# A change to a kernel

A Trainium2 kernel in raw Bass. Each change is traced through the code before it is run; then its result is given, and at the end why.

## The inputs

From the reference program:

~~~python
D_MODEL = 1024
BATCH = 1
SEQ = 256
DEPTH = 1
PLE_DIM = 256
D_FF = 2816
FFN_RES_WEIGHT = 0.5
NORM_EPS = 1e-6
Q_BLOCK = 128
MLA_HEADS = 8
MLA_NOPE = 64
MLA_ROPE = 32
MLA_QK = MLA_NOPE + MLA_ROPE
MLA_V = 64
Q_LORA = 384
KV_LORA = 256
ROPE_BASE = 10000.0
SB_HEADS = 8
SB_HEAD_DIM = 64
SB_WIDTH = SB_HEADS * SB_HEAD_DIM
MLA_WIDTH = MLA_HEADS * MLA_V
COL_CQ = Q_LORA
COL_CKV = KV_LORA
COL_KROPE = MLA_ROPE
COL_SB = 3 * SB_WIDTH
COL_GATES = 2 * D_MODEL
IN_COLS = COL_CQ + COL_CKV + COL_KROPE + COL_SB + COL_GATES
SPLITS = list(np.cumsum([COL_CQ, COL_CKV, COL_KROPE, COL_SB])[:])
DEPTH_2 = 2
N_A_LAYERS = DEPTH_2 // 2
N_B_LAYERS = DEPTH_2 - N_A_LAYERS
N_HEADS = 16
HEAD_DIM = 64
N_KV_GROUPS = 4
HEADS_PER_GROUP = N_HEADS // N_KV_GROUPS
D_FF_2 = 4 * D_MODEL
CONV_WIDTH = 3
CMP_BLOCK = 32
CMP_STRIDE = 16
SEL_BLOCK = 64
SEL_TOP_N = 16
WINDOW = 512
PHI_HIDDEN = 256
N_BUCKETS = 32
MAX_DISTANCE = 128
EPS = 1e-6
NEG_INF = -1e30
FORCED_SCORE = 1e9
def setup_inputs(seed=0):
    out = dict(first_inputs(seed))
    for name, value in second_inputs(seed + 1).items():
        if name != "x":
            out[name + "_2"] = value
    return out
def setup_inputs(seed=0):
    import zlib
    import numpy as np
    out = dict(_drawn_inputs(seed))
    spreads = {}
    factors = {'ffn1_norm': 5.319,
     'mix_norm': 4.787,
     'q_latent_norm': 8.0,
     'kv_latent_norm': 8.0,
     'q_head_norm': 8.0,
     'k_head_norm': 8.0,
     'ffn2_norm': 16.116,
     'ple_norm': 200.0,
     'kv_norm_2': 10.466,
     'cmp_pe_k_2': 200.0,
     'cmp_pe_v_2': 155.781,
     'rel_bias_2': 9.742,
     'norm_mix_2': 3.404,
     'norm_mlp_2': 8.0,
     'p': 5.334,
     'w_ple_gate': 7.445,
     'w_ple_proj': 5.198}
    for name, (base, spread) in spreads.items():
        noise = np.random.default_rng([zlib.crc32(name.encode()), seed]).standard_normal(out[name].shape)
        drawn = base * np.exp(spread * noise) if base else spread * noise
        out[name] = __import__('jax').numpy.asarray(drawn.astype(out[name].dtype))
    for name, factor in factors.items():
        out[name] = (out[name] * factor).astype(out[name].dtype)
    return out
~~~

## The kernel

This version passes the check below. Parts that the changes do not touch are left out, as marked.

~~~python
from contextlib import ExitStack
import numpy as np
import concourse.bass as bass
from concourse import mybir
F32 = mybir.dt.float32
F32R = mybir.dt.float32r
BF16 = mybir.dt.bfloat16
I32 = mybir.dt.int32
ALU = mybir.AluOpType
ACT = mybir.ActivationFunctionType
AX = mybir.AxisListType
P = 128
S = 256
D = 1024
KT = D // P
# ... lines 16 to 19 left out
RING = 3
CH = 2048
HEADS, NOPE, ROPE = 8, 64, 32
QK = NOPE + ROPE
# ... lines 24 to 36 stand in the diff
    C[_name] = _at
# ... lines 38 to 43 stand in the diff
           ("blk_v", 1), ("o_nsa", 4), ("mlp1", 4)]
PC, NP, _at = {}, {}, 0
for _name, _n in _pieces:
    PC[_name], NP[_name] = _at, _n
    _at += _n
_small = [("ffn1", 8), ("mix", 8), ("c_q", 3), ("c_kv", 2), ("ffn2", 8), ("ple", 8), ("mix0", 8),
          ("mlp0", 8), ("kv", 8), ("mix1", 8), ("mlp1", 8), ("final", 8), ("conv_w", 24),
# ... lines 51 to 58 left out
CN, _at = {}, 0
for _name, _n in _const:
    CN[_name] = _at
    _at += _n
N_CONST = _at
ACC, TURN, SUMS = 0, 4, 7
# ... lines 65 to 85 left out
class Steps:
    def __init__(self, eng, sem):
        self.eng, self.sem, self.n = eng, sem, 0
    def inc(self, ins):
        ins.then_inc(self.sem, 1)
        self.n = self.n + 1
    def wait(self):
        self.eng.wait_ge(self.sem, self.n)
    def done(self, ins):
        self.inc(ins)
        self.wait()
def program(nc, x_t, p_t, positions, weights, small, consts, rel_bias, bias_rows, bias_skew, out):
    with ExitStack() as ctx:
        def sb(name, shape, dt=F32):
            return ctx.enter_context(nc.sbuf_tensor(name, shape, dt))
        def sem(name):
            return ctx.enter_context(nc.semaphore(name))
        bank = ctx.enter_context(nc.psum_tensor("bank", [P, 8, 512], F32))
        raw = sb("raw", [P, RING, CH])
# ... lines 105 to 111 stand in the diff
        x_f, y_f = sb("x_f", [P, KT, S]), sb("y_f", [P, KT, S])
        y_hl = sb("y_hl", [P, KT, 2, S], F32R)
        hidden = nc.alloc_sbuf_tensor_at("hidden", [P, 2 * MF, 2, S], F32R, offset=over)
        second = sb("second", [P, 2, 2, S])
        x_h, x_l = x_hl[:, :, 0, :], x_hl[:, :, 1, :]
        y_h, y_l = y_hl[:, :, 0, :], y_hl[:, :, 1, :]
        sq = sb("sq", [P, KT, S])
        hid_f = sb("hid_f", [P, 2, S])
        t_exp, t_a, t_b, r_sb = sb("t_exp", [P, S]), sb("t_a", [P, S]), sb("t_b", [P, S]), sb("r_sb", [P, S])
        t_ab = sb("t_ab", [P, 2, S])
        r_lat = sb("r_lat", [P, 2, S])
        r_tok = sb("r_tok", [P, 2, 2])
        t_m = sb("t_m", [P, S])
        sv = sb("sv", [P, 2, 512])
        mv = sb("mv", [P, 2, 512])
        par = sb("par", [P, N_SMALL])
        con = sb("con", [P, N_CONST])
        ones = sb("ones", [P, P])
        zeros = sb("zeros", [P, 512], BF16)
        relb = sb("relb", [33, 16])
# ... lines 132 to 138 stand in the diff
        x_in, small_in, con_in, relb_in, pos_in, p_in = (
            sem("x_in"), sem("small_in"), sem("con_in"), sem("relb_in"), sem("pos_in"), sem("p_in"))
        setup = sem("setup")
        sq_ready, ss_ready, ms_ready, r0_ready = sem("sq_ready"), sem("ss_ready"), sem("ms_ready"), sem("r0_ready")
        op_hi, op_lo = sem("op_hi"), sem("op_lo")
        second_out, sig_in = sem("second_out"), sem("sig_in")
        ffn_sig, hid_full, hid_hi, hid_lo = sem("ffn_sig"), sem("hid_full"), sem("hid_hi"), sem("hid_lo")
        acc_ready, h_upd, drained = sem("acc_ready"), sem("h_upd"), sem("drained")
        dve_step, act_step = sem("dve_step"), sem("act_step")
        ab_ready, sum_ready, r_ready, rt_mm, conv_full = (
            sem("ab_ready"), sem("sum_ready"), sem("r_ready"), sem("rt_mm"), sem("conv_full"))
        rope_ang, rope_sin = sem("rope_ang"), sem("rope_sin")
        sv_done, qk_raw, ss_head = sem("sv_done"), sem("qk_raw"), sem("ss_head")
        rq_mm, rq_done = sem("rq_mm"), sem("rq_done")
        r_head, bc_ready, normed, rot_ready, rope_cos, roped = (
            sem("r_head"), sem("bc_ready"), sem("normed"), sem("rot_ready"), sem("rope_cos"), sem("roped"))
        m_scores, m_max, m_exp, m_prob, m_pt, m_ptc, m_pv = (
            sem("m_scores"), sem("m_max"), sem("m_exp"), sem("m_prob"), sem("m_pt"), sem("m_ptc"), sem("m_pv"))
        s_z, s_abs, s_min, s_ln, s_l, s_e, s_x, s_a, s_pv = (
            sem("s_z"), sem("s_abs"), sem("s_min"), sem("s_ln"), sem("s_l"), sem("s_e"), sem("s_x"), sem("s_a"),
            sem("s_pv"))
        merged_done = sem("merged_done")
        ple_sig = sem("ple_sig")
        bias_ready, bias_out, bias_in = sem("bias_ready"), sem("bias_out"), sem("bias_in")
        bias_mm = sem("bias_mm")
        gates_done, ple_raw, g_raw = sem("gates_done"), sem("ple_raw"), sem("g_raw")
        kv_done, blk_ready = sem("kv_done"), sem("blk_ready")
# ... lines 166 to 171 stand in the diff
            sem("n_scores"), sem("n_max"), sem("n_exp"), sem("n_prob"), sem("n_pt"), sem("n_ptc"), sem("n_ptd"),
            sem("n_pv"))
        y_ready, stored = sem("y_ready"), sem("stored")
        def col(name, i=0, n=1):
# ... lines 176 to 178 left out
        ident = cst("ident", P)
        flat = lambda t: t[:, :, :].rearrange("p a b -> p (a b)")
        x_flat, sq_flat, y_flat = flat(x_f), flat(sq), flat(y_f)
        x_hlf = x_hl[:, :, :, :].rearrange("p a b c -> p (a b c)")
        x_hf, x_lf = x_hlf[:, 0:KT * S], x_hlf[:, KT * S:2 * KT * S]
        two = lambda ap: ap.rearrange("p (a b) -> p a b", a=2)
        r_two = r_sb[:, :].rearrange("p (a b) -> p a b", a=1).to_broadcast([P, 2, S])
        m_p = [x_flat[:, 384 * i:384 * i + 384] for i in range(2)]
        m_t = [x_flat[:, 768 + 384 * i:1152 + 384 * i] for i in range(2)]
        s_t1 = x_flat[:, 1536:1920]
        s_t2, s_m, s_lm = (sq_flat[:, 384 * i:384 * i + 384] for i in range(3))
        s_p = [sq_flat[:, 1152 + 384 * i:1536 + 384 * i] for i in range(2)]
        v_cmp = mv[:, 0, 0:64]
        c_stat = mv[:, 1, 160:288].rearrange("p (a q h) -> p a q h", a=4, q=2)
        k_cmp = mv[:, 1, 0:64].rearrange("p (j e n) -> p j e n", j=2, e=2)
# ... lines 194 to 202 stand in the diff
        cos_part = (v_pad[64:96, :, 0:S], t_ab[64:96, :, :])
        z_bank = (1, 3)
        sb_q, sb_k = y_f[:, 0:4, :], y_f[:, 4:8, :]
        gate = gate_or_bias
        lat_raw = heads[:, 0:5, :]
# ... lines 208 to 214 stand in the diff
        block = ctx.enter_context(nc.Block())
        @block.sync
        def _(sp):
            sp.dma_start(h[:, :, :], x_t).then_inc(x_in, 16)
            sp.dma_start(par[:, :], small).then_inc(small_in, 16)
            for c in range(RING):
                sp.dma_start(raw[:, c, :], weights[c]).then_inc(raw_landed[c], 16)
            sp.dma_start(con[:, :], consts).then_inc(con_in, 16)
            sp.dma_start(relb[0:32, :], rel_bias).then_inc(relb_in, 16)
            sp.dma_start(pos_i[64:96, :], positions.partition_broadcast(32)).then_inc(pos_in, 16)
            with sp.Fori(1, N_CHUNKS // RING) as i:
                for j in range(RING):
                    sp.wait_ge(lo_split, RING * i + (j - RING + 1))
# ... lines 228 to 233 left out
        def _(pool):
# ... lines 235 to 240 left out
            def low(stage):
                b = HID[stage]
                for j in range(UPS[stage]):
                    pool.wait_ge(hid_hi, b + j + 1)
                    if stage in ("ffn1", "ffn2"):
                        at, src = slice(j, j + 1), hid_f[:, 0:1, :]
                    else:
                        at, src = slice(2 * j, 2 * j + 2), hid_f[:, :, :]
# ... lines 249 to 269 left out
            pool.dma_start(heads[:, 0:2, :], p_t).then_inc(p_in, 16)
            pool.wait_ge(p_in, 16)
            low("ffn2")
            low("mlp0")
            pool.wait_ge(chunk_used, C["mlp0"] + 2 * MF)
            toeplitz = bass.AP(tensor=bias_skew, offset=P - 1, ap=[[LINE, P], [P * SKEW, G_HEADS], [1, S]])
            pool.dma_start(gate_or_bias[:, :, :], toeplitz).then_inc(bias_in, 16)
# ... lines 277 to 282 stand in the diff
            st = Steps(act, act_step)
            def split(c, s, turn):
                act.wait_ge(raw_landed[s], 16 * turn)
                nc.scalar.activation(w_hi[:, s, :], raw[:, s, :], ACT.Copy).then_inc(hi_split, 1)
            def nxt(c):
                if c + RING < N_CHUNKS:
                    act.wait_ge(chunk_used, c + 1)
                    split(c + RING, c % RING, (c + RING) // RING + 1)
# ... lines 291 to 297 left out
            def hi(dst, src, full_sem=None, full_value=None, free=None):
                if full_sem is not None:
                    act.wait_ge(full_sem, full_value)
                if free is not None:
                    act.wait_ge(chunk_used, free)
                nc.scalar.activation(dst, src, ACT.Copy).then_inc(op_hi, 1)
# ... lines 304 to 428 left out
            def m_front(hd):
                act.wait_ge(m_max, hd + 1)
                for q in range(2):
                    c = slice(0, 128) if q == 0 else slice(128, 384)
                    o = 4 * (hd % 2) + q
                    nc.scalar.activation(m_p[hd % 2][:, c], m_p[hd % 2][:, c], ACT.Exp, scale=q_scale[:, q, hd:hd + 1],
                                         bias=stat[:, 8 + o:9 + o], accum_out=stat[:, 16 + o:17 + o]).then_inc(m_exp, 1)
# ... lines 436 to 501 left out
            c = C["kv_raw"]
            nxt(c)
            for j in range(4):
# ... lines 505 to 551 stand in the diff
            downs("mlp1", "final", None)
        @block.vector
        def _(dve):
            st = Steps(dve, dve_step)
            V = nc.vector
            def split(s, count):
                dve.wait_ge(hi_split, count)
                V.tensor_tensor(w_lo[:, s, :], raw[:, s, :], w_hi[:, s, :].bitcast(F32), ALU.subtract).then_inc(lo_split, 1)
            def nxt(c):
                if c + RING < N_CHUNKS:
                    split(c % RING, c + RING + 1)
# ... lines 563 to 572 left out
            def rsqrt(name, ss, rows=slice(0, P), width=D, r_out=None, last=None):
# ... lines 574 to 579 left out
                ins = V.scalar_tensor_tensor(out=r_out, in0=t_a[rows, :], scalar=1.5, in1=t_exp[rows, :],
# ... lines 581 to 585 left out
            def gained_lo(dst, src, hi_part, name, a, b):
                made[0] += 1
                dve.wait_ge(op_hi, made[0])
                for t in range(a, b):
                    ins = V.scalar_tensor_tensor(out=dst[:, t - a, :], in0=src[:, t - a, :], scalar=col(name, t),
# ... lines 591 to 912 left out
            def conv_turn(i):
                st.n = i * 8 + n
                for j in range(2):
# ... lines 916 to 920 left out
                    for k in range(3):
                        tap = 2 - k
                        w = par[:, bass.ds(i * 2 + (SM["conv_w"] + 8 * tap + j), 1)]
                        src = v_pad[:, j, tap:tap + S]
# ... lines 925 to 954 left out
            for w in range(2):
# ... lines 956 to 961 left out
                for half in range(2):
                    for e in range(2):
                        rows = slice(64 * half, 64 * half + 64)
                        src = t_ab[64 * e:64 * e + 64, :, :].rearrange("p a (n l) -> p l a n", l=16)
                        dst = y_flat[rows, 960 * w:960 * w + 960].rearrange("p (l g n) -> p l g n", l=16, g=4)
                        for t in range(2):
                            ins = V.tensor_tensor(dst[:, :, 2 * t + e, :], src[:, :, t, half:half + NCMP],
# ... lines 969 to 974 left out
            for w in range(2):
                dve.wait_ge(chunk_used, C["k_att"] + w + 1)
                V.tensor_tensor((n_ks, n_kw)[w], two(bank[:, (6, 0)[w], :]), r_two, ALU.mult).then_inc(kv_done, 1)
                nxt(C["k_att"] + w)
            dve.wait_ge(rt_mm, 2)
            st.done(V.tensor_copy(r_tok[:, 0, :], bank[:, SUMS, 0:256:128]))
            for w in range(2):
                dve.wait_ge(chunk_used, C["v_att"] + w + 1)
                for t in range(2):
                    V.tensor_scalar((n_vs, n_vw)[w][:, t, :], bank[:, (1, 2)[w], t * 256:t * 256 + 256],
                                    r_tok[:, 0, t:t + 1], None, ALU.mult).then_inc(kv_done, 1)
# ... lines 986 to 999 stand in the diff
            dve.wait_ge(g_sig, 1)
# ... lines 1001 to 1073 stand in the diff
                        st.done(V.tensor_reduce(by_head(c_sum[:, q, :]), c, AX.X, ALU.add))
                    st.done(V.reciprocal(c_rec, c_sum))
                    for q in range(2):
                        g0 = nsa_g[:, q, 0:48:3].rearrange("p (g t) -> p t g", g=4)
                        st.done(V.tensor_tensor(by_head(c_fac[:, q, :]), by_head(c_rec[:, q, :]), g0, ALU.mult))
# ... lines 1079 to 1086 stand in the diff
            factor("mlp1")
            st.done(V.tensor_tensor(t_b[:, :], r_sb[:, :], r_sb[:, :], ALU.mult))
            ups("mlp1")
            downs("mlp1", 1.0, "final", None, None)
            factor("final")
            for t in range(KT):
                ins = V.scalar_tensor_tensor(out=x_f[:, t, :], in0=h[:, t, :], scalar=col("final", t),
# ... lines 1094 to 1097 left out
        def _(pe):
            mm = nc.tensor.matmul
# ... lines 1100 to 1103 left out
            def wide(out_, s, c, m, x, start, stop):
                kw = dict(skip_group_check=True)
# ... lines 1106 to 1109 left out
            def pair(s, bk, x, pieces=None):
                if pieces is None:
                    for t in range(2):
                        for k in range(KT):
                            last = product(bank[:, bk, t * S:(t + 1) * S], s, k * 256 + t * P, P, x[:, k, :, :],
                                           k == 0, k == KT - 1)
                    return last
                n = NP[pieces]
                for p in range(n):
                    pe.wait_ge(op_lo, PC[pieces] + p + 1)
                    for t in range(2):
                        for k in range(KT // n * p, KT // n * (p + 1)):
                            last = product(bank[:, bk, t * S:(t + 1) * S], s, k * 256 + t * P, P, x[:, k, :, :],
                                           k == 0 and t == 0, k == KT - 1, skip_group_check=True)
                return last
# ... lines 1125 to 1144 left out
            def tokens(s, bk, width, kts, x, base, first, last_):
                for t in range(2):
                    for n, k in enumerate(kts):
                        tok = slice(t * P, t * P + P)
                        c = base + n * width if isinstance(base, int) else base[n]
                        o = bk(t)
                        a, b = x[:, k, 0, tok], x[:, k, 1, tok]
                        wh, wl = w_hi[:, s, c:c + width], w_lo[:, s, c:c + width]
                        kw = dict(skip_group_check=True)
                        mm(o, a, wh, start=first and n == 0, stop=False, **kw)
                        mm(o, a, wl, start=False, stop=False, **kw)
                        ins = mm(o, b, wh, start=False, stop=last_ and n == len(kts) - 1, **kw)
                return ins
# ... lines 1158 to 1291 left out
            for hd in range(HEADS + 1):
# ... lines 1293 to 1308 left out
                if hd >= 1:
# ... lines 1310 to 1323 left out
                    cols = slice(g * 64, g * 64 + 64)
# ... lines 1325 to 1336 left out
            for half in range(2):
                for w in range(2):
# ... lines 1339 to 1341 left out
                    for o in range(4):
                        dst = bank[:, 4 * half + 2 * w + o // 2, (o % 2) * S:(o % 2) * S + S]
# ... lines 1344 to 1368 left out
            with pe.Fori(1, 4) as i:
                for j in range(3):
                    arrived(i * 3 + (c + j + 1))
                    pe.wait_ge(drained, i * 3 + (DRAIN["conv"] + j - 2))
                    pair((c + j) % RING, TURN + j, x_hl).then_inc(chunk_used, 1)
# ... lines 1374 to 1379 left out
            pair(c % RING, TURN + 1, x_hl).then_inc(chunk_used, 1)
            project("k_att", [6, 0], x_hl, None)
            transposed_factors(2, r_sb)
            for w in range(2):
                c = C["v_att"] + w
# ... lines 1385 to 1498 stand in the diff
NSA_ORDER = [(2 * (t // 4) + e) * 4 + t % 4 for t in range(8) for e in range(2)]
def make_constants():
    c = np.zeros((P, N_CONST), np.float32)
    def put(name, a, row=0):
        c[row:row + a.shape[0], CN[name]:CN[name] + a.shape[1]] = a
# ... lines 1504 to 1528 left out
def pack_weights(w):
# ... lines 1530 to 1535 left out
    def rows(a, kt=None):
        return a.reshape(-1, P, a.shape[1]).transpose(1, 0, 2)
    def pairs(a):
        for n in range(0, a.shape[1], 256):
            add(rows(a[:, n:n + 256]))
# ... lines 1541 to 1563 left out
    for half in range(2):
# ... lines 1565 to 1574 left out
    for i in range(4):
        for a, b in ((tile(1, 2 * i), tile(2, 2 * i)), (tile(1, 2 * i + 1), tile(2, 2 * i + 1)),
                     (tile(0, 2 * i), tile(0, 2 * i + 1))):
            add(rows(np.concatenate([a, b], 1)))
    pairs(w["a_w_out_2"][0])
    mlp(w["mlp_w1_2"][0], w["mlp_w2_2"][0])
# ... lines 1581 to 1590 stand in the diff
    assert out.shape == (N_CHUNKS, P, CH), out.shape
    return out
def pack_small(w):
    s = np.zeros((P, N_SMALL), np.float32)
    s_cols = lambda v: v.reshape(-1, P).T
# ... lines 1596 to 1609 left out
def kernel(**inputs):
# ... lines 1611 to 1613 left out
    tok = lambda a: np.ascontiguousarray(a.T.reshape(-1, P, S).transpose(1, 0, 2))
# ... lines 1615 to 1633 left out
~~~

## The check

Each version is built for the chip and then run in the instruction-level simulator with its race detector on. The run must end, and the outputs must be finite and agree with the reference within bounds. A version can fail by a data race, a semaphore race, a deadlock, NaN or inf, wrong values, a read of memory that it has not written, or a refusal by the build. The simulator fills memory that was never written with NaN and refuses most reads of bytes that still belong to an earlier tile.

## Change 1, to the kernel above

~~~diff
--- before.py
+++ after.py
@@ -24,13 +24,14 @@
 NCMP = S // 16 - 1
 NVALID0 = 7
 G_HEADS = 16
+PAIRS = G_HEADS // 2
 LINE = 384
 SKEW = LINE + 1
 UPDATES = 4
 _sizes = [("ffn1", FF + FF // 2), ("latent", 3), ("sb_q", 2), ("sb_k", 2), ("sb_v", 2), ("q_up", 2),
           ("kv_up", 1), ("gates", 8), ("branch", 4), ("w_out", 4), ("ffn2", FF + FF // 2),
           ("ple_gate0", 1), ("ple_proj", 1), ("ple_gate", 3), ("conv_in", 12), ("conv_out", 4), ("mlp0", 2 * MF),
-          ("kv_raw", 2), ("k_att", 2), ("v_att", 2), ("nsa_q", 4), ("nsa_gate", 1), ("phi", 4),
+          ("kv_raw", 2), ("k_att", 2), ("v_att", 2), ("nsa_q0", 1), ("nsa_gate", 1), ("phi", 4), ("nsa_q", 3),
           ("nsa_out", 4), ("mlp1", 2 * MF)]
 C, _at = {}, 0
 for _name, _n in _sizes:
@@ -38,6 +39,9 @@
     _at += _n
 N_CHUNKS = _at
 assert N_CHUNKS % RING == 0
+NSA_Q = [C["nsa_q0"]] + [C["nsa_q"] + j for j in range(3)]
+NSA_Q_BANK = (4, 5, 6, 7)
+PHI_BANK = (7, 0)
 PLE_GATE = [C["ple_gate0"]] + [C["ple_gate"] + j for j in range(3)]
 _pieces = [("ffn1", 4), ("mix", 8), ("c_q", 2), ("c_kv", 1), ("o", 4), ("merged", 4), ("ffn2", 4), ("p", 1),
            ("ple", 8), ("mix0", 4), ("conv", 4), ("mlp0", 4), ("kv", 8), ("mix1", 4), ("blk_k", 1),
@@ -105,7 +109,10 @@
         w_hl = sb("w_hl", [P, RING, 2, CH], F32R)
         w_hi, w_lo = w_hl[:, :, 0, :], w_hl[:, :, 1, :]
         h = sb("h", [P, KT, S])
+        x_at = nc.sbuf_base
         x_hl = sb("x_hl", [P, KT, 2, S], F32R)
+        nsa_t = nc.alloc_sbuf_tensor_at("nsa_t", [P, 2, 2, 768], F32, offset=x_at)
+        nsa_p = nc.alloc_sbuf_tensor_at("nsa_p", [P, 4, S], F32, offset=x_at + 2 * 2 * 768 * 4)
         over = nc.sbuf_base
         gate_or_bias = sb("gate_or_bias", [P, 16, S])
         heads = sb("heads", [P, 16, S])
@@ -132,7 +139,7 @@
         bias_1d = sb("bias_1d", [16, 384])
         pos_i, rope_tab = sb("pos_i", [P, S], I32), sb("rope_tab", [P, 2, S])
         v_pad = sb("v_pad", [P, 2, S + 2])
-        stat = sb("stat", [P, 64])
+        stat = sb("stat", [P, 96])
         raw_landed = [sem(f"raw_landed{i}") for i in range(RING)]
         hi_split, lo_split, chunk_used = sem("hi_split"), sem("lo_split"), sem("chunk_used")
         first_hi, first_lo = sem("first_hi"), sem("first_lo")
@@ -166,6 +173,7 @@
         phi_t = sem("phi_t")
         phi_sig, phi_hid, phi_mm, cmp_done = sem("phi_sig"), sem("phi_hid"), sem("phi_mm"), sem("cmp_done")
         q_done, g_sig = sem("q_done"), sem("g_sig")
+        n_rec = sem("n_rec")
         c_scores, c_sub, c_exp, c_prob, c_pt, c_ptc = (
             sem("c_scores"), sem("c_sub"), sem("c_exp"), sem("c_prob"), sem("c_pt"), sem("c_ptc"))
         n_scores, n_max, n_exp, n_prob, n_pt, n_ptc, n_ptd, n_pv = (
@@ -194,9 +202,9 @@
         nsa_g = mv[:, 1, 64:160].rearrange("p (a b) -> p a b", a=2)
         cmp_hid = sv[:, 0, 0:240].rearrange("p (w k n) -> p w k n", w=2, k=2)
         phi_h = sv[0:60, 1, :].rearrange("p (w n) -> p w n", w=2)
-        n_pa = [x_flat[:, 512 * i:512 * i + 512] for i in range(3)]
-        n_pb = [x_flat[:, 1536 + 256 * i:1792 + 256 * i] for i in range(2)] + [t_ab[:, 0, :]]
-        n_t = [sq_flat[:, 768 * i:768 * i + 768] for i in range(2)]
+        n_pa = [x_flat[:, 512 * i:512 * i + 512] for i in range(4)] + [
+            second[:, i, :, :].rearrange("p a b -> p (a b)") for i in range(2)]
+        n_pb = [t_ab[:, i, :] for i in range(2)] + [nsa_p[:, i, :] for i in range(4)]
         c_p = y_flat[:, 0:1024].rearrange("p (q t g n) -> p q t g n", q=2, t=4, g=4)
         c_t = y_flat[:, 1024:2048]
         c_n = (NVALID0, NCMP)
@@ -208,7 +216,7 @@
         n_q, n_ks, n_kw, n_vs, n_vw = heads[:, 0:8, :], heads[:, 8:10, :], heads[:, 10:12, :], heads[:, 12:14, :], heads[:, 14:16, :]
         k_rope = t_b
         def n_parts(k):
-            pa, pb = n_pa[k % 3], n_pb[k % 3]
+            pa, pb = n_pa[k % 6], n_pb[k % 6]
             return pa[:, 0:256], pa[:, 256:512], pb[:, 0:128], pb[:, 128:256]
         pair_bank = (1, 2, 3, 4, 5, 0, 1, 2)
         q_scale, q_minus = (stat[:, 32 + 16 * i:48 + 16 * i].rearrange("p (t h) -> p t h", t=2) for i in range(2))
@@ -277,6 +285,14 @@
             pool.wait_ge(bias_in, 16)
             pool.wait_ge(op_lo, PC["blk_v"] + 1)
             nc.gpsimd.memset(y_flat[:, 0:1024], 0.0).then_inc(setup, 1)
+            for k in range(G_HEADS):
+                o = 16 * (k % 6)
+                pool.wait_ge(n_rec, k + 1)
+                for m, ap in enumerate(n_parts(k)):
+                    at = 3 * NSA_ORDER[k] + 1 + m % 2
+                    ins = nc.gpsimd.tensor_scalar(ap, ap, stat[:, o + 12 + m:o + 13 + m],
+                                                  nsa_g[:, 1 - m // 2, at:at + 1], ALU.mult, ALU.mult)
+                ins.then_inc(n_prob, 1)
             low("mlp1")
         @block.scalar
         def _(act):
@@ -505,47 +521,61 @@
                 gained_hi(y_h[:, 2 * j:2 * j + 2, :], h[:, 2 * j:2 * j + 2, :], "mix1", 2 * j, 2 * j + 2)
             for j in range(1, 6):
                 nxt(c + j)
-            hi(x_hf[:, 0:960], y_flat[:, 0:960], blk_ready, 4, C["nsa_q"])
+            hi(x_hf[:, 0:960], y_flat[:, 0:960], blk_ready, 4, C["nsa_q0"])
             hi(x_hf[:, 960:1920], y_flat[:, 960:1920], blk_ready, 8)
-            for j in range(4):
-                nxt(C["nsa_q"] + j)
+            nxt(C["nsa_q0"])
             act.wait_ge(g_raw, 1)
             nc.scalar.activation(nsa_g[:, :, :], nsa_g[:, :, :], ACT.Sigmoid).then_inc(g_sig, 1)
             nxt(C["nsa_gate"])
-            for w in range(2):
-                nxt(C["phi"] + w)
-            for w in range(2):
+            nxt(C["phi"])
+            def phi_gate(w):
                 act.wait_ge(chunk_used, C["phi"] + 2 * w + 2)
                 if w == 1:
                     act.wait_ge(phi_hid, 1)
-                nc.scalar.activation(t_exp[0:60, :], bank[0:60, (7, 3)[w], 0:256], ACT.Sigmoid).then_inc(phi_sig, 1)
+                nc.scalar.activation(t_exp[0:60, :], bank[0:60, PHI_BANK[w], 0:256], ACT.Sigmoid).then_inc(phi_sig, 1)
+            phi_gate(0)
+            nxt(C["phi"] + 1)
+            nxt(C["phi"] + 2)
+            phi_gate(1)
             nc.scalar.preload_act_table_set("natural_log_exp_and_others")
-            for k in range(G_HEADS + 2):
-                if k == 3:
+            nxt(C["phi"] + 3)
+            def n_exps(k):
+                act.wait_ge(n_max, k + 1)
+                o = 16 * (k % 6)
+                for m, ap in enumerate(n_parts(k)):
+                    nc.scalar.activation(ap, ap, ACT.Exp, bias=stat[:, o + 4 + m:o + 5 + m],
+                                         accum_out=stat[:, o + 8 + m:o + 9 + m]).then_inc(n_exp, 1)
+            def n_copies(t, e):
+                act.wait_ge(n_pt, 2 * t + e + 1)
+                if t >= 2:
+                    act.wait_ge(n_pv, t - 1)
+                if e == 0:
+                    nc.scalar.activation(nsa_t[:, t % 2, 0, 0:512], bank[:, 5, :], ACT.Copy).then_inc(n_ptc, 1)
+                else:
+                    nc.scalar.activation(nsa_t[:, t % 2, 1, 512:768], bank[:, 7, 256:512], ACT.Copy).then_inc(n_ptc, 1)
+            n_exps(0)
+            n_exps(1)
+            nxt(NSA_Q[1])
+            n_exps(2)
+            n_exps(3)
+            nxt(NSA_Q[2])
+            for q in range(2):
+                c = c_p[:, q, :, :, 0:c_n[q]]
+                act.wait_ge(c_sub, q + 1)
+                nc.scalar.activation(c, c, ACT.Exp).then_inc(c_exp, 1)
+            for t in range(2, PAIRS + 2):
+                for e in range(2):
+                    if t < PAIRS:
+                        n_exps(2 * t + e)
+                    n_copies(t - 2, e)
+                if t == 3:
                     act.wait_ge(c_pt, 1)
                     nc.scalar.activation(c_t[:, 512:1024], bank[:, 1, :], ACT.Copy).then_inc(c_ptc, 1)
-                if k >= 2:
-                    act.wait_ge(n_pt, 2 * k - 3)
-                    if k >= 4:
-                        act.wait_ge(n_pv, k - 3)
-                    nc.scalar.activation(n_t[k % 2][:, 0:512], bank[:, 6, :], ACT.Copy).then_inc(n_ptc, 1)
-                if k < G_HEADS:
-                    act.wait_ge(n_max, k + 1)
-                    o = 16 * (k % 3)
-                    for m, ap in enumerate(n_parts(k)):
-                        nc.scalar.activation(ap, ap, ACT.Exp, bias=stat[:, o + 4 + m:o + 5 + m],
-                                             accum_out=stat[:, o + 8 + m:o + 9 + m]).then_inc(n_exp, 1)
-                if k in (1, 2):
-                    nxt(C["phi"] + k + 1)
-                if k == 1:
-                    for q in range(2):
-                        c = c_p[:, q, :, :, 0:c_n[q]]
-                        act.wait_ge(c_sub, q + 1)
-                        nc.scalar.activation(c, c, ACT.Exp).then_inc(c_exp, 1)
-                if k % 4 == 3 and k >= 7:
-                    m = k // 4 - 1
-                    hi(y_h[:, 2 * m:2 * m + 2, :], two(bank[:, m % 2, :]), n_pv, 4 * m + 4)
-            hi(y_h[:, 6:8, :], two(bank[:, 1, :]), n_pv, G_HEADS)
+                    nxt(NSA_Q[3])
+                if t in (5, 7, 9):
+                    m = (t - 5) // 2
+                    hi(y_h[:, 2 * m:2 * m + 2, :], two(bank[:, m % 2, :]), n_pv, 2 * m + 2)
+            hi(y_h[:, 6:8, :], two(bank[:, 1, :]), n_pv, PAIRS)
             w = C["nsa_out"]
             norm("mlp1", x_h, w, (w, w + 1, w + 2), w + 3)
             ups("mlp1")
@@ -986,14 +1016,15 @@
                 nxt(C["v_att"] + w)
             lo(x_lf[:, 0:960], y_flat[:, 0:960], x_hf[:, 0:960])
             lo(x_lf[:, 960:1920], y_flat[:, 960:1920], x_hf[:, 960:1920])
-            for j in range(4):
-                dve.wait_ge(chunk_used, C["nsa_q"] + j + 1)
-                V.scalar_tensor_tensor(out=n_q[:, 2 * j:2 * j + 2, :], in0=two(bank[:, TURN + j % 3, :]), scalar=0.125,
-                                       in1=r_two, op0=ALU.mult, op1=ALU.mult).then_inc(q_done, 1)
-                nxt(C["nsa_q"] + j)
+            def query(j):
+                dve.wait_ge(chunk_used, NSA_Q[j] + 1)
+                V.scalar_tensor_tensor(out=n_q[:, 2 * j:2 * j + 2, :], in0=two(bank[:, NSA_Q_BANK[j], :]),
+                                       scalar=0.125, in1=r_two, op0=ALU.mult, op1=ALU.mult).then_inc(q_done, 1)
+            query(0)
+            nxt(NSA_Q[0])
             dve.wait_ge(chunk_used, C["nsa_gate"] + 1)
             for t in range(2):
-                ins = V.tensor_scalar(nsa_g[:, t, :], bank[:, SUMS, t * 48:t * 48 + 48], r_tok[:, 0, t:t + 1], None,
+                ins = V.tensor_scalar(nsa_g[:, t, :], bank[:, 5, t * 48:t * 48 + 48], r_tok[:, 0, t:t + 1], None,
                                       ALU.mult)
             ins.then_inc(g_raw, 1)
             nxt(C["nsa_gate"])
@@ -1001,73 +1032,91 @@
             g0 = nsa_g[:, 0, 0:48:3]
             st.done(V.tensor_scalar(g0, g0, cst("has_any", 1), None, ALU.mult))
             V.memset(mv[:, 1, 0:64], 0.0)
-            for w in range(2):
-                nxt(C["phi"] + w)
-            for w in range(2):
+            nxt(C["phi"])
+            def phi_silu(w):
                 dve.wait_ge(phi_sig, w + 1)
-                V.tensor_tensor(phi_h[:, w, :], bank[0:60, (7, 3)[w], 0:256], t_exp[0:60, :],
+                V.tensor_tensor(phi_h[:, w, :], bank[0:60, PHI_BANK[w], 0:256], t_exp[0:60, :],
                                 ALU.mult).then_inc(phi_hid, 1)
+            phi_silu(0)
+            nxt(C["phi"] + 1)
+            nxt(C["phi"] + 2)
+            phi_silu(1)
+            dve.wait_ge(bias_in, 16)
+            def n_tops(k):
+                t, e, o = k // 2, k % 2, 16 * (k % 6)
+                bias = gate_or_bias[:, NSA_ORDER[k], :]
+                dve.wait_ge(n_scores, k + 1)
+                if t >= 3:
+                    dve.wait_ge(n_pt, 2 * (t - 2))
+                a, b = bank[:, 2 + e, :], bank[:, 4, 256 * e:256 * e + 256]
+                for m, (dst, src) in enumerate(zip(n_parts(k), (a[:, 0:256], a[:, 256:512], b[:, 0:128],
+                                                                b[:, 128:256]))):
+                    st.inc(V.tensor_tensor_reduce(dst, src, bias if m < 2 else bias[:, 128:256], 1.0, -3e38,
+                                                  ALU.add, ALU.max, stat[:, o + m:o + m + 1]))
+                st.wait()
+                V.tensor_scalar(stat[:, o + 4:o + 8], stat[:, o:o + 4], -1.0, None, ALU.mult).then_inc(n_max, 1)
+            def n_recs(k):
+                o = 16 * (k % 6)
+                dve.wait_ge(n_exp, 4 * k + 4)
+                V.reciprocal(stat[:, o + 12:o + 16], stat[:, o + 8:o + 12]).then_inc(n_rec, 1)
+            def n_copies(t, e):
+                dve.wait_ge(n_pt, 2 * t + e + 1)
+                if t >= 2:
+                    dve.wait_ge(n_pv, t - 1)
+                if e == 0:
+                    V.tensor_copy(nsa_t[:, t % 2, 0, 512:768], bank[:, 7, 0:256]).then_inc(n_ptd, 1)
+                else:
+                    V.tensor_copy(nsa_t[:, t % 2, 1, 0:512], bank[:, 6, :]).then_inc(n_ptd, 1)
+            n_tops(0)
+            n_tops(1)
+            nxt(C["phi"] + 3)
+            n_recs(0)
+            query(1)
             dve.wait_ge(phi_t, 1)
-            V.tensor_copy(sv[:, 0, 0:240], bank[:, 0, 0:240]).then_inc(phi_hid, 1)
+            V.tensor_copy(sv[:, 0, 0:240], bank[:, 1, 0:240]).then_inc(phi_hid, 1)
+            n_recs(1)
+            nxt(NSA_Q[1])
             dve.wait_ge(phi_mm, 1)
             for e in range(2):
                 rows = slice(64 * e, 64 * e + 64)
-                src = bank[rows, 1, 0:32].rearrange("p (a b) -> p a b", a=2)
+                src = bank[rows, 1, 256:288].rearrange("p (a b) -> p a b", a=2)
                 ins = V.tensor_copy(k_cmp[rows, :, e, 0:NCMP], src[:, :, 0:NCMP])
             ins.then_inc(cmp_done, 1)
             for g in range(4):
                 rows = slice(32 * g, 32 * g + NCMP)
-                ins = V.tensor_copy(v_cmp[rows, :], bank[rows, 1, 64:128])
+                ins = V.tensor_copy(v_cmp[rows, :], bank[rows, 1, 320:384])
             ins.then_inc(cmp_done, 1)
-            dve.wait_ge(bias_in, 16)
+            query(2)
+            n_tops(2)
+            n_tops(3)
+            n_recs(2)
+            nxt(NSA_Q[2])
+            n_recs(3)
+            query(3)
             c_max, c_sum, c_rec, c_fac = (c_stat[:, m, :, :] for m in range(4))
             by_head = lambda ap: ap.rearrange("p (t g) -> p t g", t=4)
-            for k in range(G_HEADS + 2):
-                if k < G_HEADS:
-                    o = 16 * (k % 3)
-                    bias = gate_or_bias[:, NSA_ORDER[k], :]
-                    dve.wait_ge(n_scores, k + 1)
-                    if k >= 3:
-                        dve.wait_ge(n_pt, 2 * (k - 2))
-                    a, b = bank[:, 4 - 2 * (k % 2), :], bank[:, 5 - 2 * (k % 2), :]
-                    for m, (dst, src) in enumerate(zip(n_parts(k), (a[:, 0:256], a[:, 256:512], b[:, 0:128],
-                                                                    b[:, 128:256]))):
-                        st.inc(V.tensor_tensor_reduce(dst, src, bias if m < 2 else bias[:, 128:256], 1.0, -3e38,
-                                                      ALU.add, ALU.max, stat[:, o + m:o + m + 1]))
-                    st.wait()
-                    V.tensor_scalar(stat[:, o + 4:o + 8], stat[:, o:o + 4], -1.0, None, ALU.mult).then_inc(n_max, 1)
-                if k == 3:
-                    dve.wait_ge(c_pt, 1)
-                    V.tensor_copy(c_t[:, 0:512], bank[:, 0, :]).then_inc(c_ptc, 1)
-                if k >= 2:
-                    dve.wait_ge(n_pt, 2 * k - 2)
-                    if k >= 4:
-                        dve.wait_ge(n_pv, k - 3)
-                    V.tensor_copy(n_t[k % 2][:, 512:768], bank[:, 7, 0:256]).then_inc(n_ptd, 1)
-                if 1 <= k <= G_HEADS:
-                    g, o = k - 1, 16 * ((k - 1) % 3)
-                    dve.wait_ge(n_exp, 4 * k)
-                    st.done(V.reciprocal(stat[:, o + 12:o + 16], stat[:, o + 8:o + 12]))
-                    for m, ap in enumerate(n_parts(g)):
-                        at = 3 * NSA_ORDER[g] + 1 + m % 2
-                        ins = V.tensor_scalar(ap, ap, stat[:, o + 12 + m:o + 13 + m],
-                                              nsa_g[:, 1 - m // 2, at:at + 1], ALU.mult, ALU.mult)
-                    ins.then_inc(n_prob, 1)
-                if k in (1, 2):
-                    nxt(C["phi"] + k + 1)
-                if k == 1:
-                    dve.wait_ge(c_scores, 1)
-                    dve.wait_ge(setup, 6)
-                    for q in range(2):
-                        c = c_p[:, q, :, :, 0:c_n[q]]
-                        first = (159, 31)[q]
-                        bs = gate_or_bias[:, :, first:256:16].rearrange("p (g t) n -> p t g n", g=4)
-                        src = bank[:, q, :].rearrange("p (t g n) -> p t g n", t=4, g=4)[:, :, :, 0:c_n[q]]
-                        st.done(V.tensor_tensor(c, src, bs, ALU.add))
-                        st.done(V.tensor_reduce(by_head(c_max[:, q, :]), c, AX.X, ALU.max))
-                        mx = c_max[:, q, :].rearrange("p (t g n) -> p t g n", t=4, n=1).to_broadcast([P, 4, 4, c_n[q]])
-                        V.tensor_tensor(c, c, mx, ALU.subtract).then_inc(c_sub, 1)
-                if k == 2:
+            dve.wait_ge(c_scores, 1)
+            dve.wait_ge(setup, 6)
+            for q in range(2):
+                c = c_p[:, q, :, :, 0:c_n[q]]
+                first = (159, 31)[q]
+                bs = gate_or_bias[:, :, first:256:16].rearrange("p (g t) n -> p t g n", g=4)
+                src = bank[:, q, :].rearrange("p (t g n) -> p t g n", t=4, g=4)[:, :, :, 0:c_n[q]]
+                st.done(V.tensor_tensor(c, src, bs, ALU.add))
+                st.done(V.tensor_reduce(by_head(c_max[:, q, :]), c, AX.X, ALU.max))
+                mx = c_max[:, q, :].rearrange("p (t g n) -> p t g n", t=4, n=1).to_broadcast([P, 4, 4, c_n[q]])
+                V.tensor_tensor(c, c, mx, ALU.subtract).then_inc(c_sub, 1)
+            for t in range(2, PAIRS + 2):
+                if t < PAIRS:
+                    n_tops(2 * t)
+                    n_tops(2 * t + 1)
+                n_copies(t - 2, 0)
+                if t < PAIRS:
+                    n_recs(2 * t)
+                n_copies(t - 2, 1)
+                if t < PAIRS:
+                    n_recs(2 * t + 1)
+                if t == 2:
                     dve.wait_ge(c_exp, 2)
                     for q in range(2):
                         c = c_p[:, q, :, :, 0:c_n[q]]
@@ -1079,8 +1128,12 @@
                         c = c_p[:, q, :, :, 0:c_n[q]]
                         fac = c_fac[:, q, :].rearrange("p (t g n) -> p t g n", t=4, n=1).to_broadcast([P, 4, 4, c_n[q]])
                         V.tensor_tensor(c, c, fac, ALU.mult).then_inc(c_prob, 1)
-                if k % 4 == 3 and k >= 7:
-                    m = k // 4 - 1
+                if t == 3:
+                    dve.wait_ge(c_pt, 1)
+                    V.tensor_copy(c_t[:, 0:512], bank[:, 0, :]).then_inc(c_ptc, 1)
+                    nxt(NSA_Q[3])
+                if t in (5, 7, 9):
+                    m = (t - 5) // 2
                     lo(y_l[:, 2 * m:2 * m + 2, :], two(bank[:, m % 2, :]), y_h[:, 2 * m:2 * m + 2, :])
             lo(y_l[:, 6:8, :], two(bank[:, 1, :]), y_h[:, 6:8, :])
             project_out("nsa_out", "mlp1", x_h, x_l)
@@ -1385,114 +1438,133 @@
                 arrived(c + 1)
                 tokens(c % RING, lambda t: bank[:, 1 + w, t * 256:t * 256 + 256], 256, range(KT), x_hl, 0, True,
                        True).then_inc(chunk_used, 1)
-            for j in range(4):
-                c = C["nsa_q"] + j
+            T = nc.tensor.transpose
+            kw = dict(skip_group_check=True)
+            def query(j):
+                c = NSA_Q[j]
                 arrived(c + 1)
-                if j == 0:
-                    pe.wait_ge(blk_ready, 8)
-                if j == 2:
-                    pe.wait_ge(kv_done, 3)
-                if j == 3:
-                    pe.wait_ge(q_done, 1)
-                pair(c % RING, TURN + j % 3, y_hl, "mix1" if j == 0 else None).then_inc(chunk_used, 1)
+                pair(c % RING, NSA_Q_BANK[j], y_hl, "mix1" if j == 0 else None).then_inc(chunk_used, 1)
+            def n_score(t):
+                if t >= 1:
+                    pe.wait_ge(n_max, 2 * t)
+                j = t // 4
+                def piece(e, o, tok, keys):
+                    r = slice(64 * e, 64 * e + 64)
+                    return mm(o, n_q[r, t, tok], heads[r, keys[0], keys[1]], start=True, stop=True, **kw)
+                q0, q1 = slice(0, 128), slice(128, 256)
+                sel, win = (8 + j, slice(0, 256)), (10 + j, slice(0, 256))
+                near = (slice(8 + j, 12, 2), slice(0, 128))
+                piece(0, bank[:, 2, 0:256], q1, sel)
+                piece(1, bank[:, 3, 0:256], q1, sel)
+                piece(0, bank[:, 4, 0:256], q0, near)
+                piece(1, bank[:, 3, 256:512], q1, win)
+                piece(0, bank[:, 2, 256:512], q1, win).then_inc(n_scores, 1)
+                piece(1, bank[:, 4, 256:512], q0, near).then_inc(n_scores, 1)
+            def n_turn(t):
+                for e in range(2):
+                    (s1, w1, s0, w0) = n_parts(2 * t + e)
+                    pe.wait_ge(n_prob, 2 * t + e + 1)
+                    if t >= 1:
+                        pe.wait_ge(n_ptc, 2 * t)
+                        pe.wait_ge(n_ptd, 2 * t)
+                    a, b = bank[:, 5 + e, :], bank[:, 7, 256 * e:256 * e + 256]
+                    T(a[:, 0:128], s0, ident)
+                    T(a[:, 128:256], s1[:, 0:128], ident)
+                    T(a[:, 256:384], w0, ident)
+                    T(a[:, 384:512], w1[:, 0:128], ident)
+                    T(b[:, 0:128], s1[:, 128:256], ident)
+                    T(b[:, 128:256], w1[:, 128:256], ident).then_inc(n_pt, 1)
+            def n_out(t):
+                pe.wait_ge(n_ptc, 2 * t + 2)
+                pe.wait_ge(n_ptd, 2 * t + 2)
+                if t >= 4 and t % 2 == 0:
+                    pe.wait_ge(op_lo, PC["o_nsa"] + t // 2 - 1)
+                for part in range(5):
+                    for e in range(2):
+                        grp = 2 * (t // 4) + e
+                        cols, own = slice(64 * grp, 64 * grp + 64), slice(32 * grp, 32 * grp + NCMP)
+                        nt = nsa_t[:, t % 2, e, :]
+                        o = bank[64 * e:64 * e + 64, t // 2 % 2, (t % 2) * S:(t % 2) * S + S]
+                        if part == 0:
+                            mm(o, n_vs[:, 0, cols], nt[:, 0:256], start=True, stop=False, **kw)
+                        elif part == 1:
+                            mm(o, n_vw[:, 0, cols], nt[:, 256:512], start=False, stop=False, **kw)
+                        elif part == 2:
+                            mm(o, v_cmp[own, :], c_t[own, (t % 4) * S:(t % 4) * S + S], start=False, stop=False, **kw)
+                        elif part == 3:
+                            mm(o[:, 128:256], n_vs[:, 1, cols], nt[:, 512:640], start=False, stop=False, **kw)
+                        else:
+                            ins = mm(o[:, 128:256], n_vw[:, 1, cols], nt[:, 640:768], start=False, stop=True, **kw)
+                ins.then_inc(n_pv, 1)
+            pe.wait_ge(kv_done, 2)
+            query(0)
             arrived(C["nsa_gate"] + 1)
-            tokens(C["nsa_gate"] % RING, lambda t: bank[:, SUMS, t * 48:t * 48 + 48], 48, range(KT), y_hl, 0,
+            tokens(C["nsa_gate"] % RING, lambda t: bank[:, 5, t * 48:t * 48 + 48], 48, range(KT), y_hl, 0,
                    True, True).then_inc(chunk_used, 1)
             pe.wait_ge(op_lo, PC["blk_v"] + 1)
-            pe.wait_ge(g_raw, 1)
+            pe.wait_ge(kv_done, 8)
             for w in range(2):
                 for half in range(2):
                     c = C["phi"] + 2 * w + half
                     arrived(c + 1)
                     for l in range(8):
-                        a, o = 960 * w + (8 * half + l) * 60, bank[0:120, (7, 3)[w], 0:256]
+                        a, o = 960 * w + (8 * half + l) * 60, bank[0:120, PHI_BANK[w], 0:256]
                         wh, wl = (t[:, c % RING, l * 256:l * 256 + 256] for t in (w_hi, w_lo))
                         mm(o, x_hf[:, a:a + 120], wh, start=half == 0 and l == 0, stop=False)
                         mm(o, x_hf[:, a:a + 120], wl, start=False, stop=False)
                         last = mm(o, x_lf[:, a:a + 120], wh, start=False, stop=half == 1 and l == 7)
                     last.then_inc(chunk_used, 1)
-            pe.wait_ge(kv_done, 8)
-            pe.wait_ge(q_done, 4)
-            T = nc.tensor.transpose
-            def n_score(k):
-                if k >= 2:
-                    pe.wait_ge(n_max, k - 1)
-                t, e = k // 2, k % 2
-                r, j = slice(64 * e, 64 * e + 64), t // 4
-                keys = heads[r, 8 + j:12:2, :]
-                mm(bank[:, 4 - 2 * e, :], n_q[r, t, 128:256], keys, start=True, stop=True)
-                mm(bank[:, 5 - 2 * e, 0:256], n_q[r, t, 0:128], keys[:, :, 0:128], start=True,
-                   stop=True).then_inc(n_scores, 1)
+            pe.wait_ge(q_done, 1)
+            n_score(0)
+            pe.wait_ge(g_raw, 1)
+            query(1)
             for w in range(2):
                 pe.wait_ge(phi_hid, w + 1)
                 for k in range(2):
                     at = 120 * w + 60 * k
-                    ins = T(bank[:, 0, at:at + 60], phi_h[:, w, P * k:P * k + P], con[0:60, CN["ident"]:CN["ident"] + 60])
+                    ins = T(bank[:, 1, at:at + 60], phi_h[:, w, P * k:P * k + P], con[0:60, CN["ident"]:CN["ident"] + 60])
             ins.then_inc(phi_t, 1)
+            query(2)
             pe.wait_ge(phi_hid, 3)
-            kw = dict(skip_group_check=True)
             for g in range(4):
                 e = g % 2
                 for k in range(2):
-                    mm(bank[64 * e:64 * e + 64, 1, (g // 2) * 16:(g // 2) * 16 + NCMP],
+                    at = 256 + (g // 2) * 16
+                    mm(bank[64 * e:64 * e + 64, 1, at:at + NCMP],
                        col("phi_k2", k * 64, 64), cmp_hid[:, 0, k, g * NCMP:(g + 1) * NCMP],
                        start=k == 0, stop=k == 1, **kw)
             for g in range(4):
                 for k in range(2):
-                    ins = mm(bank[32 * g:32 * g + NCMP, 1, 64:128], cmp_hid[:, 1, k, g * NCMP:(g + 1) * NCMP],
+                    ins = mm(bank[32 * g:32 * g + NCMP, 1, 320:384], cmp_hid[:, 1, k, g * NCMP:(g + 1) * NCMP],
                              col("phi_v2", k * 64, 64), start=k == 0, stop=k == 1, **kw)
             ins.then_inc(phi_mm, 1)
-            b6, b7 = bank[:, 6, :], bank[:, 7, :]
-            for k in range(G_HEADS + 3):
-                if k < G_HEADS:
-                    n_score(k)
-                if k == 1:
-                    pe.wait_ge(cmp_done, 2)
-                    for t in range(KT):
-                        at = (t % 4) * 128 + (t // 4) * 64
-                        for q in range(2):
-                            o = bank[:, q, at:at + 64].rearrange("p (e n) -> p e n", e=2)[:, :, 0:c_n[q]]
-                            ins = mm(o, n_q[:, t, P * q:P * q + P], k_cmp[:, t // 4, :, 0:c_n[q]], start=True,
-                                     stop=True)
-                    ins.then_inc(c_scores, 1)
-                if k == 3:
+            n_score(1)
+            query(3)
+            pe.wait_ge(q_done, 4)
+            pe.wait_ge(cmp_done, 2)
+            for t in range(KT):
+                at = (t % 4) * 128 + (t // 4) * 64
+                for q in range(2):
+                    o = bank[:, q, at:at + 64].rearrange("p (e n) -> p e n", e=2)[:, :, 0:c_n[q]]
+                    ins = mm(o, n_q[:, t, P * q:P * q + P], k_cmp[:, t // 4, :, 0:c_n[q]], start=True, stop=True)
+            ins.then_inc(c_scores, 1)
+            for t in range(2, PAIRS + 3):
+                if t < PAIRS:
+                    n_score(t)
+                if t - 2 < PAIRS:
+                    n_turn(t - 2)
+                if t == 3:
                     for q in range(2):
                         pe.wait_ge(c_prob, q + 1)
-                        for t in range(4):
-                            at = (t % 2) * S + q * P
-                            ins = T(bank[:, t // 2, at:at + P],
-                                    y_flat[:, 512 * q + 128 * t:512 * q + 128 * t + 128], ident)
+                        for i in range(4):
+                            at = (i % 2) * S + q * P
+                            ins = T(bank[:, i // 2, at:at + P],
+                                    y_flat[:, 512 * q + 128 * i:512 * q + 128 * i + 128], ident)
                     ins.then_inc(c_pt, 1)
-                if 2 <= k <= G_HEADS + 1:
-                    (s1, w1, s0, w0) = n_parts(k - 2)
-                    pe.wait_ge(n_prob, k - 1)
-                    if k >= 3:
-                        pe.wait_ge(n_ptc, k - 2)
-                        pe.wait_ge(n_ptd, k - 2)
-                    T(b6[:, 0:128], s0, ident)
-                    T(b6[:, 128:256], s1[:, 0:128], ident)
-                    T(b6[:, 256:384], w0, ident)
-                    T(b6[:, 384:512], w1[:, 0:128], ident).then_inc(n_pt, 1)
-                    T(b7[:, 0:128], s1[:, 128:256], ident)
-                    T(b7[:, 128:256], w1[:, 128:256], ident).then_inc(n_pt, 1)
-                if k == 3:
                     pe.wait_ge(c_ptc, 2)
-                if k >= 3:
-                    g = k - 3
-                    nt = n_t[g % 2]
-                    t, e = g // 2, g % 2
-                    grp = 2 * (t // 4) + e
-                    cols, own = slice(64 * grp, 64 * grp + 64), slice(32 * grp, 32 * grp + NCMP)
-                    o = bank[64 * e:64 * e + 64, t // 2 % 2, (t % 2) * S:(t % 2) * S + S]
-                    pe.wait_ge(n_ptc, g + 1)
-                    if g >= 8 and g % 4 == 0:
-                        pe.wait_ge(op_lo, PC["o_nsa"] + g // 4 - 1)
-                    mm(o, n_vs[:, 0, cols], nt[:, 0:256], start=True, stop=False)
-                    mm(o, n_vw[:, 0, cols], nt[:, 256:512], start=False, stop=False)
-                    mm(o, v_cmp[own, :], c_t[own, (t % 4) * S:(t % 4) * S + S], start=False, stop=False)
-                    pe.wait_ge(n_ptd, g + 1)
-                    mm(o[:, 128:256], n_vs[:, 1, cols], nt[:, 512:640], start=False, stop=False)
-                    mm(o[:, 128:256], n_vw[:, 1, cols], nt[:, 640:768], start=False, stop=True).then_inc(n_pv, 1)
+                if t >= 3:
+                    n_out(t - 3)
+            pe.wait_ge(op_lo, PC["o_nsa"] + 3)
             project("nsa_out", range(4), y_hl, "o_nsa")
             feed_forward("mlp1", x_hl, 10)
             sum_squares(11)
@@ -1581,10 +1653,12 @@
     for k in (0, 1, 2, 4, 3, 5):
         add(rows(w["w_kv_2"][:, 256 * k:256 * k + 256]))
     qg = w["b_w_qg_2"][0]
-    pairs(qg[:, :D].reshape(D, 16, 64)[:, NSA_ORDER].reshape(D, D))
+    q = qg[:, :D].reshape(D, 16, 64)[:, NSA_ORDER].reshape(D, D)
+    pairs(q[:, 0:256])
     add(rows(qg[:, D:]))
     for name in ("phi_k_w1_2", "phi_v_w1_2"):
         add(w[name].reshape(2, 16, 64, 256).transpose(0, 2, 1, 3).reshape(P, 16 * 256))
+    pairs(q[:, 256:])
     pairs(w["b_w_o_2"][0].reshape(16, 64, D)[NSA_ORDER].reshape(D, D))
     mlp(w["mlp_w1_2"][1], w["mlp_w2_2"][1])
     out = np.stack(chunks)
~~~

### Trace

**1. Hunks in order.**
- `PAIRS = 8`. Chunks reordered: `nsa_q0`(1), `nsa_gate`, `phi`(4), `nsa_q`(3); the total is unchanged.
- `NSA_Q`, `NSA_Q_BANK = (4,5,6,7)`, `PHI_BANK = (7,0)`.
- `nsa_t` and `nsa_p` alias `x_hl`. `stat` grows to 96. New semaphore `n_rec`.
- `n_pa` and `n_pb` get six slots (`x_flat`, `second`, `t_ab`, `nsa_p`), indexed `k % 6`.
- Pool takes over the probability scaling (`n_rec` in, `n_prob` out).
- ACT and DVE: phi, exps, copies and `nxt` reordered, with pair loops.
- PE: `query` works per weight chunk, and `n_score`, `n_turn`, `n_out` work per pair. Gate moves to bank 5, phi transposes to bank 1.
- `pack_weights` splits q into 256 + 768 columns.

**2. Alias sizes.** `x_hl` is 8·2·256·4 = 16384 B. `nsa_t` is 2·2·768·4 = 12288 B, and `nsa_p` is 4096 B at offset 12288. The total is 16384 B and fits. `stat` needs 16·5+16 = 96 columns. The host order is q[0:256], gate, phi, q[256:], which matches `_sizes`.

**3. Are the aliases overwritten while `x_hf`/`x_lf` are live?**
- The phi matmuls read `x_hf` and `x_lf`, the latter up to element 2048+1980, so into the `nsa_p` bytes.
- The first `nsa_p` write is `n_tops(2)` (slot 2). It waits `n_scores >= 3`, incremented by a matmul of `n_score(1)`.
- That matmul is issued after the phi matmuls. The Trainium skill, "PSUM — Partial Sum Buffer", states that matmuls start and complete in program order, so the write is ordered.
- `nsa_t` is first written after `n_pt >= 1`, later still. Each half is written under the name `nsa_t` before `n_out` reads it: columns 0:512 and 512:768 for both e, guarded by `n_ptc` and `n_ptd` at `2t+2`.

**4. Pool operands.** `ap`, `stat` and `nsa_g` are all SBUF, fp32. Each instruction works in place on its own partitions. The inputs are ordered by `n_rec`, which follows `n_exp >= 4k+4`. `nsa_g` is ordered by DVE's earlier `g_sig` wait. No PSUM operand appears.

**5. Weight ring and deadlock.** Let n = `nsa_q0`, gate = n+1, phi = n+2..n+5, q1..q3 = n+6..n+8. `nxt(c)` splits chunk c+3.
- ACT `nxt(phi)` gives n+5, and `nxt(phi+1)` gives q1.
- `nxt(phi+2)` gives q2, and `nxt(phi+3)` gives q3.
- DVE's `nxt(phi+3)` comes after `n_tops(0)` and `n_tops(1)`, which need `n_score(0)`. The wait in front of that is `q_done >= 1`.
- PE `query(1)` needs `g_raw`, already given.
- PE `n_score(1)` needs `n_max >= 2`, already given.
- DVE `query(2)` precedes `n_tops(2)`, and PE `query(2)` precedes `n_score(1)`.
- PE `q_done >= 4` waits on DVE `query(3)`, which follows `n_recs(2)` and `n_recs(3)`. Those need ACT `n_exps(2)` and `n_exps(3)`, behind `nxt(NSA_Q[1])`, whose chunk is already used.

No cycle forms in this part.

**6. Pair loop counts.**
- t=2: PE `n_score(2)` waits `n_max >= 4`. `n_turn(0)` waits `n_prob` 1 and 2.
- t=3: DVE `n_tops(6)` reuses slot 0 and waits `n_pt >= 2`, which is `n_turn(0)` complete. PE `c_prob` is produced in DVE's t=2.
- PE's `c_ptc >= 2` wait needs ACT and DVE at t=3. Their `n_copies(1,·)` need `n_pt` 3 and 4, issued before that wait, and no `n_pv`.
- t=4: `n_copies(2,·)` waits `n_pv >= 1` from `n_out(0)`.
- Last: `n_out(7)` waits `n_ptc >= 16` and `n_ptd >= 16`. Each engine makes 8·2 = 16 copies.

The counts agree.

**7. Bank 4, `query(0)` then `n_score(0)`.** PE waits `q_done >= 1` before `n_score(0)` overwrites bank 4, which closes it. For bank 5, `query(1)` waits `g_raw`. For bank 6, `pe.wait_ge(kv_done, 8)` precedes `query(2)`. For bank 7, `query(3)` follows `phi_hid >= 3`, so the phi reads are done. `n_score(1)` reads `n_q[r, 1]`, written by `query(0)`. Who last read banks 4 and 5 before `query(0)` and the gate depends on lines left out.

**8. Row tiles in `n_score`.** `piece(e, ...)` reads `n_q[r, ...]` with `r = 64e:64e+64`, so e=0 and e=1 are different row tiles.
- Banks written in order: 2 (e0), 3 (e1), 4 (e0), 3 (e1), 2 (e0), 4 (e1).
- Do two row tiles write one bank? Bank 4 receives `piece(0, bank[:, 4, 0:256], q0, near)` and `piece(1, bank[:, 4, 256:512], q0, near)`, both over all 128 partitions, with no wait between them.
- The Trainium skill, "TensorE: Matmul & The Clock Gate", states that matmuls in different row groups run concurrently.
- Between the two writes stands the fifth piece, in row tile 0. It plausibly starts only when the third piece has streamed, so hardware overlap is doubtful. No semaphore orders them, so this stays a possible conflict.

**9. Bank 4, PE write against DVE read.**
- `n_scores` increments on the fifth piece (value 2t+1) and on the sixth (value 2t+2).
- `n_tops(2t)` does `dve.wait_ge(n_scores, k + 1)`, which is 1 for t=0. The fifth piece meets it.
- DVE then reads `a = bank[:, 2, :]` (m=0, 1) and `b = bank[:, 4, 0:256]` (m=2, 3).
- The sixth piece, `piece(1, bank[:, 4, 256:512], q0, near)`, writes bank 4 on all four quadrants and signals only value 2. DVE does not wait for 2 until `n_tops(1)`.
- The `st.inc` calls add no wait on PE.
- So the DVE read of bank 4 columns 0:256 and the PE write of columns 256:512 are unordered.
- The Trainium skill, "PSUM — Partial Sum Buffer", states that two engines on one bank and quadrant collide even at disjoint columns, and that guards go by bank, not by address.
- The removed code kept the heads in separate banks (4/5 and 2/3), so this sharing is new. It occurs at every t, first at t=0.

**10. Remaining bank sharing.**
- Bank 7: DVE `n_copies(t, 0)` reads `bank[:, 7, 0:256]` after `n_pt >= 2t+1`, while PE's e=1 transposes write `bank[:, 7, 256:512]`, signalled only at 2t+2. Those transposes sit behind `n_prob >= 2t+2` from the Pool, so real overlap in time is plausible.
- ACT `n_copies(t, 1)` reads `bank[:, 7, 256:512]` with no order against DVE's read of 0:256.
- Bank 0: phi w=1 is written after `kv_done >= 8`. `c_scores` overwrites banks 0 and 1 after `cmp_done >= 2`, which closes it.
- Bank 1: `phi_mm` writes after `phi_hid >= 3`.
- `start=True` on the second piece of a bank clears bits only, and nothing accumulates there. In `n_out`, e=0 and e=1 use different quadrants.
- `stat` is 96 wide and now overlaps `q_scale` more widely; its other users are in lines left out.

**11. Weighing.** Sizes, counts and the ring hold, and no byte-level race was found. The bank-level faults are unordered on every schedule. Bank 4 (step 9) is met first, at `n_tops(0)` against the sixth piece of `n_score(0)`, followed by bank 7 (step 10). The doubt is whether the detector judges by bank or only by bytes and actual overlap; the Trainium skill does not say. The forecast is a PSUM bank conflict.

Verdict before the run: it fails with a data race (chance of passing: 36 in 100).

### Result

The version failed with a data race.

~~~text
PsumBankConflict: PSUM bank conflict (core 0): PE WRITE(bank) and the earlier PE WRITE(bank) both use PSUM bank 4, partitions 0-31, and nothing orders them: the earlier instruction is PE instruction #6041 and engine PE is only synchronized with PE instructions through #5966. PSUM collision: two Tensor Engine matmuls from different row tiles (stationary operands at SBUF partitions 0 and 64, tiling mode 64x128) write the same PSUM bank quadrant (partitions 0-127 and 0-127) without ordering. The PE array runs different row tiles of one tiling mode concurrently; on trn2 this is NRT error 1004 (PSUM_COLLISION) at 4 or more fp32 columns per matmul and silently wrong sums at 1-2 columns.
Prior Instruction I-10883 :  PE Matmult out=[dt.float32@bank_set+2048:[[4096, 128], [1, 256]]] in=[dt.float32@heads_set+2048:[[4096, 64], [512, 2], [1, 128]], dt.float32@heads_set:[[4096, 64], [1, 128]]] start_tensor_calc=True stop_tensor_calc=True tile_size=(64, 128) tile_position=(0, 0) 
Current Instruction I-10886 :  PE Matmult out=[dt.float32@bank_set+2304:[[4096, 128], [1, 256]]] in=[dt.float32@heads_set+264192:[[4096, 64], [512, 2], [1, 128]], dt.float32@heads_set+262144:[[4096, 64], [1, 128]]] start_tensor_calc=True stop_tensor_calc=True tile_size=(64, 128) tile_position=(64, 0)  update:S[n_scores]++1
~~~

## Trying a fix

Step 8 found it: I-10883 is `piece(0, bank[:, 4, 0:256], ...)`, I-10886 `piece(1, bank[:, 4, 256:512], ...)`, PE #6041 the earlier, synchronization only through #5966. A PE wait must separate them. Steps 9 and 10 name the bank 4 and bank 7 reads mended too.

~~~diff
--- before.py
+++ after.py
@@ -553,5 +553,5 @@
                     nc.scalar.activation(nsa_t[:, t % 2, 0, 0:512], bank[:, 5, :], ACT.Copy).then_inc(n_ptc, 1)
                 else:
-                    nc.scalar.activation(nsa_t[:, t % 2, 1, 512:768], bank[:, 7, 256:512], ACT.Copy).then_inc(n_ptc, 1)
+                    nc.scalar.activation(nsa_t[:, t % 2, 1, 0:512], bank[:, 6, :], ACT.Copy).then_inc(n_ptc, 1)
             n_exps(0)
             n_exps(1)
@@ -1046,5 +1046,5 @@
                 t, e, o = k // 2, k % 2, 16 * (k % 6)
                 bias = gate_or_bias[:, NSA_ORDER[k], :]
-                dve.wait_ge(n_scores, k + 1)
+                dve.wait_ge(n_scores, 2 * t + 2)
                 if t >= 3:
                     dve.wait_ge(n_pt, 2 * (t - 2))
@@ -1061,5 +1061,5 @@
                 V.reciprocal(stat[:, o + 12:o + 16], stat[:, o + 8:o + 12]).then_inc(n_rec, 1)
             def n_copies(t, e):
-                dve.wait_ge(n_pt, 2 * t + e + 1)
+                dve.wait_ge(n_pt, 2 * t + 2)
                 if t >= 2:
                     dve.wait_ge(n_pv, t - 1)
@@ -1067,5 +1067,5 @@
                     V.tensor_copy(nsa_t[:, t % 2, 0, 512:768], bank[:, 7, 0:256]).then_inc(n_ptd, 1)
                 else:
-                    V.tensor_copy(nsa_t[:, t % 2, 1, 0:512], bank[:, 6, :]).then_inc(n_ptd, 1)
+                    V.tensor_copy(nsa_t[:, t % 2, 1, 512:768], bank[:, 7, 256:512]).then_inc(n_ptd, 1)
             n_tops(0)
             n_tops(1)
@@ -1460,4 +1460,5 @@
                 piece(1, bank[:, 3, 256:512], q1, win)
                 piece(0, bank[:, 2, 256:512], q1, win).then_inc(n_scores, 1)
+                pe.wait_ge(n_scores, 2 * t + 1)
                 piece(1, bank[:, 4, 256:512], q0, near).then_inc(n_scores, 1)
             def n_turn(t):
~~~

The fifth piece's increment to `2 * t + 1` follows the third piece, so the new PE wait orders both bank 4 writes. DVE reads bank 4 only after both heads, and alone reads bank 7 after both transposes. Semaphore totals are unchanged, and each longer wait depends on work issued earlier, so no deadlock is expected. A later fault in the reused slots, or one resting on left-out lines, could still show. Chance of passing: 83 in 100.

The patched version passed the check.

The run confirms that the patched version passes; it was not run on a chip. The patch cures the reported conflict. Waiting for the fifth piece gives up its overlap with the sixth, where the third alone needed the wait. DVE's bank 2 reads and its copy of the first head's bank 7 half now wait for the second head. No run tested the bank 4 and bank 7 read hunks alone.

## Why change 1 failed

The rule: matmuls from different row tiles of one tiling mode may not write one PSUM bank and quadrant without ordering between them. The message and the Trainium skill, "PSUM — Partial Sum Buffer", both state it. Before the change each head had its own banks, `4 - 2 * e` and `5 - 2 * e`. A chip is exposed too: the skill measured error 1004 at 4 or more fp32 columns, and these writes have 256.

The trace in hindsight. The final ranking rested on a different pair. Step 8 named the reported pair but called overlap "doubtful", a guess about timing; the message needs only missing order.

Step 11 is false: "Bank 4 (step 9) is met first"; the two PE writes of step 8 were reported first. Step 10 is false: "overlaps `q_scale` more widely"; slot 2 already covered `q_scale` (32:48), and the new overlap is `q_minus` (48:64). Steps 7 and 10 leaned on left-out lines.

The result settles step 11's doubt for this pair: the detector judges by bank and quadrant, not bytes. The conflicts of steps 9 and 10 were never run alone; the patched version orders DVE's reads after the PE writes and takes the ACT read off bank 7.

To carry over. When matmuls whose operands start at different SBUF partitions (here 0 and 64) are repacked into PSUM, list bank and quadrant per row tile. Any bank quadrant written by two row tiles of one tiling mode needs a completion semaphore and a PE wait, or an explicit drain, between them. Disjoint columns do not replace that wait, and here the two matmuls in between did not either.
